# Earlier second modulation and gate products inside attention, with new PSUM bank assignments and dense unit order

A Trainium2 kernel in raw Bass, reviewed for correctness before it was run.

## The reference

~~~python
import math
import jax, jax.numpy as jnp
from jax import lax
import numpy as np
D_MODEL = 1024
BATCH = 1
SEQ = 256
DEPTH = 2
HEAD_DIM = 64
A_HEADS = D_MODEL // (4 * HEAD_DIM)
B_HEADS = D_MODEL // (2 * HEAD_DIM)
C_HEADS = D_MODEL // HEAD_DIM
A_QK = A_HEADS * 2 * HEAD_DIM
A_VW = A_HEADS * 2 * HEAD_DIM
B_W = B_HEADS * HEAD_DIM
C_W = C_HEADS * HEAD_DIM
EVEN_SPLITS = (A_QK, 2 * A_QK, 2 * A_QK + A_VW, 2 * A_QK + A_VW + B_W,
               2 * A_QK + A_VW + 2 * B_W, 2 * A_QK + A_VW + 3 * B_W)
EVEN_IN = 2 * A_QK + A_VW + 3 * B_W + B_HEADS
EVEN_OUT = A_VW + B_W
N_GROUPS = 4
N_EXPERTS = 8
TOP_K = 2
D_EXPERT = D_MODEL // 2
ROPE_THETA = 10000.0
Q_BLOCK = 128
RMS_EPS = 1e-6
FORGET_BIAS = 3.0
MAX_POS_OFFSET = 1024
kernel_name = 'hybrid_diff_fox_stickbreak_hmoe'
def rms_norm(x, g):
    xf = x.astype(jnp.float32)
    y = xf * lax.rsqrt(jnp.mean(xf * xf, axis=-1, keepdims=True) + RMS_EPS)
    return (y * g.astype(jnp.float32)).astype(x.dtype)
def rope(x, positions):
    d = x.shape[-1]
    half = d // 2
    inv = ROPE_THETA ** (-2.0 * jnp.arange(half, dtype=jnp.float32) / d)
    ang = positions.astype(jnp.float32)[..., None] * inv
    cos = jnp.cos(ang)[:, :, None, :]
    sin = jnp.sin(ang)[:, :, None, :]
    xf = x.astype(jnp.float32)
    x1, x2 = xf[..., :half], xf[..., half:]
    return jnp.concatenate([x1 * cos - x2 * sin, x2 * cos + x1 * sin], axis=-1).astype(x.dtype)
def causal_mask(i0, i1, strict):
    t = jnp.arange(i0, i1)[:, None]
    s = jnp.arange(i1)[None, :]
    return (t > s) if strict else (t >= s)
def sweep_query_blocks(block_fn, seq):
    return jnp.concatenate([block_fn(i0, i0 + Q_BLOCK) for i0 in range(0, seq, Q_BLOCK)], axis=1)
def diff_fox_mixer(h, positions, w_in, b_f, qn_a, kn_a, lam, subln_g, qn_b, kn_b, w_out, layer_idx):
    bsz, seq, _ = h.shape
    scale = HEAD_DIM ** -0.5
    proj = h @ w_in
    qa, ka, va, qb, kb, vb, fb = jnp.split(proj, list(EVEN_SPLITS), axis=-1)
    qa = rope(rms_norm(qa.reshape(bsz, seq, 2 * A_HEADS, HEAD_DIM), qn_a), positions)
    ka = rope(rms_norm(ka.reshape(bsz, seq, 2 * A_HEADS, HEAD_DIM), kn_a), positions)
    qa = qa.reshape(bsz, seq, A_HEADS, 2, HEAD_DIM)
    ka = ka.reshape(bsz, seq, A_HEADS, 2, HEAD_DIM)
    va = va.reshape(bsz, seq, A_HEADS, 2 * HEAD_DIM)
    lambda_init = 0.8 - 0.6 * math.exp(-0.3 * layer_idx)
    lam32 = lam.astype(jnp.float32)
    lam_full = (jnp.exp(jnp.sum(lam32[0] * lam32[1])) - jnp.exp(jnp.sum(lam32[2] * lam32[3]))
                + lambda_init)
    def diff_block(i0, i1):
        s = jnp.einsum('bqhcd,bkhcd->bhcqk', qa[:, i0:i1], ka[:, :i1]).astype(jnp.float32) * scale
        p = jax.nn.softmax(jnp.where(causal_mask(i0, i1, False), s, -jnp.inf), axis=-1)
        w = (p[:, :, 0] - lam_full * p[:, :, 1]).astype(va.dtype)
        return jnp.einsum('bhqk,bkhe->bqhe', w, va[:, :i1])
    o_a = sweep_query_blocks(diff_block, seq)
    o_a = rms_norm(o_a, subln_g) * (1.0 - lambda_init)
    qb = rms_norm(qb.reshape(bsz, seq, B_HEADS, HEAD_DIM), qn_b)
    kb = rms_norm(kb.reshape(bsz, seq, B_HEADS, HEAD_DIM), kn_b)
    vb = vb.reshape(bsz, seq, B_HEADS, HEAD_DIM)
    log_f = jax.nn.log_sigmoid((fb + b_f).astype(jnp.float32))
    cum_f = jnp.transpose(jnp.cumsum(log_f, axis=1), (0, 2, 1))
    def fox_block(i0, i1):
        s = (jnp.einsum('bqhd,bkhd->bhqk', qb[:, i0:i1], kb[:, :i1]).astype(jnp.float32) * scale
             + (cum_f[:, :, i0:i1, None] - cum_f[:, :, None, :i1]))
        p = jax.nn.softmax(jnp.where(causal_mask(i0, i1, False), s, -jnp.inf), axis=-1)
        return jnp.einsum('bhqk,bkhd->bqhd', p.astype(vb.dtype), vb[:, :i1])
    o_b = sweep_query_blocks(fox_block, seq)
    o = jnp.concatenate([o_a.reshape(bsz, seq, A_VW), o_b.reshape(bsz, seq, B_W)], axis=-1)
    return o @ w_out
def stick_breaking_mixer(h, w_in, w_out):
    bsz, seq, _ = h.shape
    scale = HEAD_DIM ** -0.5
    q, k, v = jnp.split(h @ w_in, 3, axis=-1)
    q = q.reshape(bsz, seq, C_HEADS, HEAD_DIM)
    k = k.reshape(bsz, seq, C_HEADS, HEAD_DIM)
    v = v.reshape(bsz, seq, C_HEADS, HEAD_DIM)
    def sb_block(i0, i1):
        z = jnp.einsum('bqhd,bkhd->bhqk', q[:, i0:i1], k[:, :i1]).astype(jnp.float32) * scale
        mask = causal_mask(i0, i1, True)
        log_beta = jax.nn.log_sigmoid(z)
        log_keep = jnp.where(mask, jax.nn.log_sigmoid(-z), 0.0)
        later = lax.cumsum(log_keep, axis=3, reverse=True) - log_keep
        a = jnp.where(mask, jnp.exp(log_beta + later), 0.0).astype(v.dtype)
        return jnp.einsum('bhqk,bkhd->bqhd', a, v[:, :i1])
    o = sweep_query_blocks(sb_block, seq)
    return o.reshape(bsz, seq, C_W) @ w_out
def hier_moe(h, w_gr, b_gr, w_er, b_er, w1, w3, w2):
    bsz, seq, d = h.shape
    hf = h.reshape(bsz * seq, d)
    g_prob = jax.nn.softmax((hf @ w_gr + b_gr).astype(jnp.float32), axis=-1)
    g_w, g_idx = lax.top_k(g_prob, 1)
    g_onehot = jax.nn.one_hot(g_idx[:, 0], N_GROUPS, dtype=jnp.float32)
    e_all = (jnp.einsum('nd,gde->nge', hf, w_er) + b_er).astype(jnp.float32)
    e_logits = jnp.einsum('nge,ng->ne', e_all, g_onehot)
    e_w, e_idx = lax.top_k(jax.nn.softmax(e_logits, axis=-1), TOP_K)
    e_w = e_w / jnp.sum(e_w, axis=-1, keepdims=True)
    within = jnp.einsum('nk,nke->ne', e_w, jax.nn.one_hot(e_idx, N_EXPERTS, dtype=jnp.float32))
    gate = ((g_onehot * g_w)[:, :, None] * within[:, None, :]).astype(h.dtype)
    y = jnp.zeros_like(hf)
    for g in range(N_GROUPS):
        hid = (jax.nn.silu(jnp.einsum('nd,edf->nef', hf, w1[g]))
               * jnp.einsum('nd,edf->nef', hf, w3[g]))
        y = y + jnp.einsum('nef,efd->nd', hid * gate[:, g, :, None], w2[g])
    return y.reshape(bsz, seq, d)
def setup_inputs(seed: int = 0) -> dict:
    key = jax.random.key(seed)
    ks = jax.random.split(key, 32)
    f32 = jnp.float32
    def nrm(k, shape, s):
        return jax.random.normal(k, shape, f32) * s
    n_even = (DEPTH + 1) // 2
    n_odd = DEPTH // 2
    D = D_MODEL
    positions = (jnp.arange(SEQ, dtype=jnp.int32)[None, :]
                 + jax.random.randint(ks[2], (BATCH, 1), 0, MAX_POS_OFFSET, dtype=jnp.int32))
    return {
        'x': nrm(ks[0], (BATCH, SEQ, D), 1.0),
        'c': nrm(ks[1], (BATCH, D), 1.0),
        'positions': positions,
        'mod_w': nrm(ks[3], (DEPTH, D, 6 * D), 0.5 * D ** -0.5),
        'mod_b': nrm(ks[4], (DEPTH, 6 * D), 0.02),
        'norm1_g': 1.0 + nrm(ks[5], (DEPTH, D), 0.02),
        'norm2_g': 1.0 + nrm(ks[6], (DEPTH, D), 0.02),
        'ev_w_in': nrm(ks[7], (n_even, D, EVEN_IN), D ** -0.5),
        'ev_b_f': FORGET_BIAS + nrm(ks[8], (n_even, B_HEADS), 0.5),
        'ev_qn_a': 1.0 + nrm(ks[9], (n_even, HEAD_DIM), 0.02),
        'ev_kn_a': 1.0 + nrm(ks[10], (n_even, HEAD_DIM), 0.02),
        'ev_lam': nrm(ks[11], (n_even, 4, HEAD_DIM), 0.1),
        'ev_subln_g': 1.0 + nrm(ks[12], (n_even, 2 * HEAD_DIM), 0.02),
        'ev_qn_b': 1.0 + nrm(ks[13], (n_even, HEAD_DIM), 0.02),
        'ev_kn_b': 1.0 + nrm(ks[14], (n_even, HEAD_DIM), 0.02),
        'ev_w_out': nrm(ks[15], (n_even, EVEN_OUT, D), EVEN_OUT ** -0.5),
        'od_w_in': nrm(ks[16], (n_odd, D, 3 * C_W), D ** -0.5),
        'od_w_out': nrm(ks[17], (n_odd, C_W, D), C_W ** -0.5),
        'moe_w_gr': nrm(ks[18], (DEPTH, D, N_GROUPS), D ** -0.5),
        'moe_b_gr': nrm(ks[19], (DEPTH, N_GROUPS), 0.01),
        'moe_w_er': nrm(ks[20], (DEPTH, N_GROUPS, D, N_EXPERTS), D ** -0.5),
        'moe_b_er': nrm(ks[21], (DEPTH, N_GROUPS, N_EXPERTS), 0.01),
        'moe_w1': nrm(ks[22], (DEPTH, N_GROUPS, N_EXPERTS, D, D_EXPERT), D ** -0.5),
        'moe_w3': nrm(ks[23], (DEPTH, N_GROUPS, N_EXPERTS, D, D_EXPERT), D ** -0.5),
        'moe_w2': nrm(ks[24], (DEPTH, N_GROUPS, N_EXPERTS, D_EXPERT, D), D_EXPERT ** -0.5),
    }
def reference(x, c, positions, mod_w, mod_b, norm1_g, norm2_g, ev_w_in, ev_b_f, ev_qn_a, ev_kn_a,
              ev_lam, ev_subln_g, ev_qn_b, ev_kn_b, ev_w_out, od_w_in, od_w_out, moe_w_gr, moe_b_gr,
              moe_w_er, moe_b_er, moe_w1, moe_w3, moe_w2):
    c_act = jax.nn.silu(c)
    for l in range(DEPTH):
        mod = c_act @ mod_w[l] + mod_b[l]
        shift1, scale1, gate1, shift2, scale2, gate2 = [m[:, None, :] for m in jnp.split(mod, 6, axis=-1)]
        h = rms_norm(x, norm1_g[l]) * (1.0 + scale1) + shift1
        if l % 2 == 0:
            e = l // 2
            mix = diff_fox_mixer(h, positions, ev_w_in[e], ev_b_f[e], ev_qn_a[e], ev_kn_a[e], ev_lam[e],
                                 ev_subln_g[e], ev_qn_b[e], ev_kn_b[e], ev_w_out[e], l)
        else:
            o = l // 2
            mix = stick_breaking_mixer(h, od_w_in[o], od_w_out[o])
        x = x + gate1 * mix
        h = rms_norm(x, norm2_g[l]) * (1.0 + scale2) + shift2
        x = x + gate2 * hier_moe(h, moe_w_gr[l], moe_b_gr[l], moe_w_er[l], moe_b_er[l],
                                 moe_w1[l], moe_w3[l], moe_w2[l])
    return x
_drawn_inputs = setup_inputs
def setup_inputs(seed=0):
    import zlib
    import numpy as np
    out = dict(_drawn_inputs(seed))
    spreads = {}
    factors = {'norm1_g': 6.726,
     'norm2_g': 3.399,
     'ev_qn_a': 8.0,
     'ev_kn_a': 8.0,
     'ev_lam': 2.701,
     'ev_subln_g': 8.0,
     'ev_qn_b': 8.0,
     'ev_kn_b': 8.0,
     'moe_b_gr': 8.0,
     'moe_b_er': 6.251}
    for name, (base, spread) in spreads.items():
        noise = np.random.default_rng([zlib.crc32(name.encode()), seed]).standard_normal(out[name].shape)
        drawn = base * np.exp(spread * noise) if base else spread * noise
        out[name] = __import__('jax').numpy.asarray(drawn.astype(out[name].dtype))
    for name, factor in factors.items():
        out[name] = (out[name] * factor).astype(out[name].dtype)
    return out
~~~

## The kernel before

This version passed the check below.

Parts that the change does not touch are left out, as marked.

~~~python
import math
from contextlib import ExitStack
import numpy as np
import concourse.bass as bass
from concourse import mybir
ALU = mybir.AluOpType
ACT = mybir.ActivationFunctionType
F32 = mybir.dt.float32
I32 = mybir.dt.int32
AX_X = mybir.AxisListType.X
P = 128
D = 1024
T = 256
TT = T // P
KC = D // P
DEPTH = 2
HD = 64
NHH = 16
GROUPS = 4
EXPERTS = 8
NE = GROUPS * EXPERTS
LOGITS = GROUPS + NE
FE = D // 2
FC = FE // P
SEATS = 32
ROUNDS = T // SEATS
QUADS = NE // 4
COL = 512
RING = 6
IN_UNITS = 6
OUT_UNITS = D // COL
FIRST, GATE1, SECOND, GATE2, NEXT = range(5)
MOD_ROWS = ((0, 1), (2,), (3, 4), (5,), (0, 1))
MOD_UNITS = (4, 2, 4, 2, 4)
LAST_DENSE = [("out", 0), ("out", 1), (GATE2, 0), (GATE2, 1)]
DENSE_ORDER = [[(FIRST, e) for e in range(4)] + [("in", 0), (GATE1, 0), ("in", 1), (GATE1, 1)] +
               [("in", u) for u in range(2, 6)] + [(NEXT, 0), (NEXT, 1), (NEXT, 2), (SECOND, 0), (SECOND, 1), (SECOND, 2),
                                                   (SECOND, 3), (NEXT, 3)] + LAST_DENSE,
               [("in", 0), (GATE1, 0), (GATE1, 1), ("in", 1), (SECOND, 0), ("in", 2), (SECOND, 1), (SECOND, 2),
                (SECOND, 3), ("in", 3), ("in", 4), ("in", 5)] + LAST_DENSE]
DENSE_UNITS = [len(order) for order in DENSE_ORDER]
MOD_AT = [[[order.index((g, e)) for e in range(MOD_UNITS[g]) if (g, e) in order] for g in range(5)]
          for order in DENSE_ORDER]
IN_AT = [[order.index(("in", u)) for u in range(IN_UNITS)] for order in DENSE_ORDER]
OUT_AT = [[order.index(("out", u)) for u in range(OUT_UNITS)] for order in DENSE_ORDER]
BY_DVE = [[kind in ((GATE1, SECOND) if l else (NEXT,)) for kind, _ in DENSE_ORDER[l]] for l in range(DEPTH)]
PE_UNITS = [DENSE_UNITS[l] - sum(BY_DVE[l]) for l in range(DEPTH)]
EARLY_ITEMS = TT * IN_UNITS // 2
LATE_PARTS = [{0: [(6, 0), (6, 1)], 1: [(7, 0), (7, 1)], 2: [(8, 0), (8, 1)], 3: [(9, 0), (9, 1)],
               4: [(10, 0)], 5: [(10, 1)], 6: [(11, 0)], 7: [(11, 1)]},
              {step: [(6 + step // 2, step % 2)] for step in range(12)}]
def finished(l, step):
    return [i for i, part in LATE_PARTS[l].get(step, []) if part == 1]
EXPERT_SLOTS = RING + 2
PAIR_UNITS = 24
LAST_PAIR = QUADS // 2 - 1
ALONE = (6, 7)
LAST_UNITS = list(range(12)) + [u for u in range(12) if u not in ALONE]
LAG = (2, 3)
SECOND_AT = 8
SMALL_LOADS_AT = 4
LATE_LOADS_AT = 11
ALONE_AT = 1
APART_AT = (2, 7)
SECOND_PART_AT = (14, 12)
SECOND_COLS_AT = (15, 14)
ADD_SUMS_AT = (17, 12)
NEXT_SUMS = {0: 2, 1: 2, 2: 2, 3: 2, 4: 2, 5: 1, 6: 1, 14: 1, 15: 1}
NEXT_LAST = 4 * MOD_UNITS[NEXT] - sum(NEXT_SUMS.values())
PARTS = ({FIRST: 1, GATE1: 3, SECOND: 4, GATE2: 7}, {FIRST: 5, SECOND: 8, GATE2: 10})
HT_STEPS = 12
O_SQUARE_AT = 11
COPY_FIRST_FROM = 10
O_READY_AT = (13, 12)
O_TURN_AT = (14, 13)
O_OUT_AT = (15, 14)
QUAD_UNITS = 12
EXPERT_UNITS = QUAD_UNITS * QUADS
LAYER_UNITS = PE_UNITS[0] + EXPERT_UNITS
ATT = P + T
SCALE = HD ** -0.5
EPS = 1e-6
FAR = -1e30
ROPE_THETA = 10000.0
TWO_PI_A = 6.28125
TWO_PI_B = 2.0 ** -10 + 2.0 ** -11 + 2.0 ** -12 + 2.0 ** -13 + 2.0 ** -14 + 2.0 ** -15 + 2.0 ** -16
TWO_PI_C = float(2 * math.pi - TWO_PI_A - TWO_PI_B)
ROUNDER = 1.5 * 2.0 ** 23
PI_BELOW = 3.1415925
EXP_AND_LN = "natural_log_exp_and_others"
# ... lines 91 to 109 left out
DENSE_AT, EXPERT_AT = plan_slots()
SPARE = T
# ... lines 112 to 127 left out
PAIR_FILLS = 16 * PAIR_UNITS // EXPERT_SLOTS
# ... lines 129 to 137 left out
def allocate(nc, ctx):
    m = Machine()
    def sb(name, shape, dt=F32):
        return ctx.enter_context(nc.sbuf_tensor(name, shape, dt))
    def sem(name):
        return ctx.enter_context(nc.semaphore(name))
    m.bank = [ctx.enter_context(nc.psum_tensor(f"bank{i}", [P, COL], F32)) for i in range(8)]
# ... lines 145 to 175 left out
    m.apart = [m.att[:, 0:2 * D], m.region[:, 5 * D + SPARE:7 * D + SPARE]]
    m.part = m.region[:, 6 * D:6 * D + COL]
    m.cos, m.sin = (m.region[:, 6 * D + COL + 64 * i:6 * D + COL + 64 * (i + 1)].rearrange("p (t e) -> p t e", t=TT)
                    for i in range(2))
# ... lines 180 to 219 left out
    m.rstd = sb("rstd", [P, 8])
    m.low = sb("low", [P, NHH, TT])
    m.row_sum = sb("row_sum", [P, NHH, TT])
    m.row_inv = sb("row_inv", [P, NHH, TT])
    m.r_w = sb("r_w", [P, DEPTH, KC, LOGITS])
    m.r_b = sb("r_b", [1, DEPTH, LOGITS])
# ... lines 226 to 241 left out
    m.mod_used = sem("mod_used")
    m.got = {n: sem(f"got_{n}") for n in ("x", "c", "small", "mod_cols", "late_cols", "gate_b", "router")}
    m.stored = sem("stored")
    m.dve_step = sem("dve_step")
    m.act_step = sem("act_step")
    m.pool_step = sem("pool_step")
    names = """consts eps_ready gate_b_clear f_clear f_pick_ready f_turned f_copied rows_ready c_act_done c_ready part_ready gates_summed cols_summed sums_added cols_made cols_ready row_made row_ready
        rstd_done h0_ready h1_ready hT_turned hT_dve hT_act
        proj_done proj_copied var8_ready rstd8_done qk_normed qk_turned qk_copied f_out f_abs f_exp f_ln f_ready cum_done cum_copied
        ang_ready trig_done lam_ready lam_exp
        scored sc_moved sc_ready prob_done w_ready p_turned pT_copied pv_done o_squared o_ready oT_turned oT_copied
        out_done out_moved x_added carry_ready sb_soft sb_arg sb_exp sb_masked
        x_placed routed r_arg_ready r_exp h_chunked sent_ready ranked over_ready y_ready y1_ready"""
# ... lines 255 to 290 left out
def program_sync(sp, m, a, out):
# ... lines 292 to 303 left out
    def dense_slot(l, u, slot):
        view = {"in": slot_wide, FIRST: slot_rows, SECOND: slot_rows, NEXT: slot_rows}.get(DENSE_ORDER[l][u][0], slot_tall)
        return view(m, slot)
    def alone_load(l):
        sp.dma_start(unit_tile(m.alone[:, :], ALONE[0]), expert_unit(m, a, l, QUADS - 1, ALONE[0])).then_inc(
            m.alone_full, 16)
    for l in range(DEPTH):
        g0 = l * LAYER_UNITS + PE_UNITS[l]
        for u in range(DENSE_UNITS[l]):
            if l and u <= RING:
                i = EXPERT_UNITS - len(ALONE) - EXPERT_SLOTS + (u + 1 if u else 0)
                sp.wait_ge(m.ring_used, released(l - 1, i))
            elif u >= RING:
                wait_dense(sp, m, l, u - RING)
            slot = DENSE_AT[l][u][0]
# ... lines 319 to 334 left out
        for i in range(PAIR_UNITS):
            if i < RING:
                wait_dense(sp, m, l, DENSE_UNITS[l] - RING + i)
            elif i == RING:
                sp.wait_ge(m.s["x_added"], TT * (2 * l + 1))
            elif i == RING + 1:
                sp.wait_ge(m.s["h_chunked"], TT * (l + 1))
                sp.wait_ge(m.s["x_placed"], l + 1)
# ... lines 343 to 373 left out
        for i in range(PAIR_UNITS * LAST_PAIR, EXPERT_UNITS - len(ALONE)):
            sp.wait_ge(m.ring_used, released(l, i - EXPERT_SLOTS))
            expert_load(i, i // QUAD_UNITS, unit_at(i), i // QUAD_UNITS == QUADS - 1)
    rows = out.rearrange("b (t p) d -> p (b t) d", p=P)
    for i in range(OUT_UNITS * TT):
        half, t = divmod(i, TT)
        cols = slice(half * COL, (half + 1) * COL)
        sp.wait_ge(m.s["y1_ready" if t else "y_ready"], half + 1)
        sp.dma_start(rows[:, t, cols], m.x[:, t, cols]).then_inc(m.stored, 16)
    sp.wait_ge(m.stored, 16 * OUT_UNITS * TT)
IN_ORDER = [[0, 1, 2, 3, 4, 5], [0, 2, 4, 1, 3, 5]]
def program_pool(pool, m):
# ... lines 386 to 426 left out
    for b in range(2):
        mask(m.head_row, [[-1, 8], [0, P]], 1, ALU.not_equal, 1.0, base=-64 * b).then_inc(
            step if b == 0 else m.s["rows_ready"], 1)
        pool.wait_ge(step, 17)
    pool.wait_ge(m.s["sc_moved"], NHH)
    pool.memset(m.carry[:, :], 1.0).then_inc(step, 1)
    pool.wait_ge(step, 18)
    for lo, base in ((0, -1), (P, P - 1), (2 * P, -1)):
        mask(m.carry[:, lo:lo + P], [[-1, P]], 1, ALU.is_gt, 0.0, base=base).then_inc(m.s["carry_ready"], 1)
    for hh in range(NHH):
        pool.wait_ge(m.s["sb_exp"], hh + 1)
        pool.tensor_tensor(m.pr[hh % 2][:, :], m.pr[hh % 2][:, :], m.strict[:, :], ALU.mult).then_inc(
            m.s["sb_masked"], 1)
CONSTS = 1 + HD // 2 + 3 + 4 + 2 + 4 + 2
def spread(ap, rows=P):
    return ap.partition_broadcast(rows)
def first_loads(act, m, a):
    act.dma_start(m.x[:, :, :], a["x"].rearrange("b (t p) d -> p (b t) d", p=P)).then_inc(m.got["x"], 16)
    load_mod_cols(act, m, a, 0, FIRST, m.got["mod_cols"])
def small_loads(sp, m, a):
    got = m.got["small"]
# ... lines 448 to 455 left out
    sp.wait_ge(m.s["f_clear"], 1)
    sp.dma_start(m.f_wide[:, :, 0:8], w_in[:, :, IN_UNITS * COL:IN_UNITS * COL + 8]).then_inc(got, 16)
def router_loads(eng, m, a):
    for l in range(DEPTH):
# ... lines 460 to 474 left out
def load_mod_cols(eng, m, a, l, group, got):
    lo, second = MOD_ROWS[group][0], int(group == SECOND)
    b = a["mod_b"][l].rearrange("(r p k) -> p r k", r=6, k=KC)
    eng.dma_start(m.mod_b[:, l, lo:lo + 2, :], b[:, lo:lo + 2, :]).then_inc(got, 16)
    g = a["norm2_g" if second else "norm1_g"][l].rearrange("(p k) -> p k", k=KC)
    eng.dma_start(m.norm_g[:, second, l, :], g).then_inc(got, 16)
LATE_COLS = ((0, SECOND), (1, FIRST), (1, SECOND))
GATE_B_LOADS = 4
SMALL_LOADS = 9
ROUTER_LOADS = DEPTH * (GROUPS + 3)
def program_tensor(pe, m):
    s, bank = m.s, m.bank
    def full(l, u):
        slot, count = DENSE_AT[l][u]
        pe.wait_ge(m.ring_full[slot], 16 * count)
        return slot
    def mod_products(l, group, e):
        slot = full(l, MOD_AT[l][group][e])
        if group == SECOND and e == 0:
            pe.wait_ge(s["proj_copied"], TT * IN_UNITS * (l + 1))
        if group == GATE2 and e == 0:
            pe.wait_ge(s["cols_ready"], 3 + l)
        out, rows = bank[mod_bank(group)], KC // MOD_UNITS[group]
        w = (slot_rows if rows == 2 else slot_tall)(m, slot)
        for k in range(rows * e, rows * e + rows):
            for i in range(8 // rows):
                j, first, end = (i, k == 0, k == KC - 1) if rows == 2 else (2 * (k % 2) + i, k < 2, k >= KC - 2)
                last = pe.matmul(out[32 * j:32 * j + 32, :], m.c_wide[:, k, :],
                                 w[:, k - rows * e, i * COL:(i + 1) * COL],
                                 start=first, stop=end, skip_group_check=True, tile_position=(0, 32 * j))
        last.then_inc(m.ring_used, 1)
    def keep_clock(b, n):
        for i in range(n):
            pe.matmul(bank[b][:, 0:T], m.ones[:, 0:P], m.ones[:, :], start=True, stop=True, skip_group_check=True)
    def add_sums(l):
        pe.wait_ge(s["cols_summed"], l + 1)
        pe.wait_ge(s["proj_copied"], TT * IN_UNITS * (l + 1))
        if l == 0:
            pe.wait_ge(s["cols_ready"], 2)
        out = bank[mod_bank(SECOND)]
        for j in range(4):
            i, half = divmod(j, 2)
            last = pe.matmul(out[32 * j:32 * j + 32, :], m.ones[:, 0:32], m.cols_sum[i][:, half * COL:(half + 1) * COL],
                             start=True, stop=True, skip_group_check=True, tile_position=(0, 32 * j))
        last.then_inc(s["sums_added"], 1)
    def mod_cols(l, group):
        b = bank[cols_bank(l, group)]
        pe.wait_ge(s["part_ready"], PARTS[l][group])
        for k in range(KC):
            for half in range(2):
                last = pe.matmul(b[64 * half:64 * half + 64, 2 * k:2 * k + 2], m.part[:, 64 * k:64 * k + 64],
                                 m.hot[:, half:4:2], start=True, stop=True, skip_group_check=True,
                                 tile_position=(0, 64 * half))
        last.then_inc(s["cols_made"], 1)
    def mod_row(l, group, half):
# ... lines 530 to 534 left out
        if group == GATE1 and half == 1:
            pe.wait_ge(s["row_ready"], 4 * l + 1)
        picked, rows = (m.ones[:, 0:P], m.gate_sum[:, half * COL:(half + 1) * COL]) if by_dve else (m.pick[:, half, :], m.part[:, :])
        pe.matmul(bank[row_bank(group, half)][:, :], picked, rows, start=True, stop=True).then_inc(s["row_made"], 1)
    def turn_tokens(n):
        for t in range(TT):
# ... lines 541 to 572 left out
    def project_item(l, i, parts=(0, 1)):
        u, half = divmod(i, 2)
        slot = DENSE_AT[l][IN_AT[l][u]][0]
        done = TT * IN_UNITS * l
        if 0 in parts:
            full(l, IN_AT[l][u])
            if i >= EARLY_ITEMS + 2:
                pe.wait_ge(s["proj_copied"], done + i - 1)
            elif i >= 4:
                pe.wait_ge(s["proj_copied"], done + i - 3)
        w = slot_wide(m, slot)
        if l == 1 and u % 3 < 2:
# ... lines 585 to 593 left out
    def turn_qk(j):
        pe.wait_ge(s["qk_normed"], j + 1)
        if j >= 4:
            pe.wait_ge(s["qk_copied"], j)
        elif j >= 2:
            pe.wait_ge(s["qk_copied"], j - 1)
        for c in range(4):
# ... lines 601 to 603 left out
    def project_early(l):
        for i in range(EARLY_ITEMS):
# ... lines 606 to 614 left out
            if l == 0 and i in (1, 3):
                mod_products(l, GATE1, i // 2)
    def scores(l, hh):
        c, a = hh % 8 // 2, 2 * (hh // 8)
        fox = l == 0 and hh >= 8
        if hh == 0:
            pe.wait_ge(s["proj_copied"], TT * IN_UNITS * l + EARLY_ITEMS)
            if l == 0:
                pe.wait_ge(s["qk_copied"], 4)
        if hh == 8:
            pe.wait_ge(s["proj_copied"], TT * IN_UNITS * l + EARLY_ITEMS + 4)
            if l == 0:
                pe.wait_ge(s["qk_copied"], 8)
                pe.wait_ge(s["cum_copied"], 2)
                pe.wait_ge(s["rows_ready"], 2)
        if hh >= 2:
            pe.wait_ge(s["sc_moved"] if l == 0 else s["sb_arg"], hh)
        last = {}
        for t, lo, n in ((0, 0, P), (1, P, T)):
            for half in range(2):
                rows = slice(64 * half, 64 * half + 64)
                last[half] = pe.matmul(bank[half][:, lo:lo + n], m.qk[rows, a, c, t * P:(t + 1) * P],
                                       m.qk[rows, a + 1, c, 0:n], start=True, stop=not fox, skip_group_check=True)
            for half in range(2 if fox else 0):
                rows = slice(64 * half, 64 * half + 64)
                last[half] = pe.matmul(bank[half][:, lo:lo + n], m.head_row[rows, hh - 8 + half, :],
                                       m.cum_k[rows, 0:n], start=False, stop=True, skip_group_check=True)
        for half in range(2):
            last[half].then_inc(s["scored"], 1)
# ... lines 644 to 647 left out
            pe.wait_ge(s["row_ready"], 4 * l + 2)
        for i in range(3):
            last = pe.transpose(bank[2][:, i * P:(i + 1) * P], src[:, i * P:(i + 1) * P], m.ident[:, :])
        last.then_inc(s["p_turned"], 1)
    def mix_values(l, w, n):
        pe.wait_ge(s["pT_copied"], n + 1)
        if l == 0 and w < 4:
            out, wide = w * 2 * HD, 2 * HD
        else:
            out, wide = ((w - 4) * HD + COL if l == 0 else w * HD), HD
        half, lo = divmod(out, COL)
        if l == 0 and w == 0:
            pe.wait_ge(s["cum_copied"], 2)
        if half == 1 and lo == 0:
            pe.wait_ge(s["proj_copied"], TT * IN_UNITS * (l + 1))
        pT = m.pT[w % 2]
        o0, o1 = (bank[o_bank(half, t)][:, lo:lo + wide] for t in range(TT))
        v0, v1 = (m.v[:, t, out:out + wide] for t in range(TT))
        pe.matmul(o0, pT[:, 0:P], v0, start=True, stop=True, skip_group_check=True)
        pe.matmul(o1, pT[:, P:2 * P], v0, start=True, stop=False, skip_group_check=True)
        pe.matmul(o1, pT[:, 2 * P:3 * P], v1, start=False, stop=True, skip_group_check=True).then_inc(
            s["pv_done"], 1)
    def turn_half(l, half):
        for t in range(TT):
            pe.wait_ge(s["o_ready"], 2 * TT * l + TT * half + t + 1)
            o = m.normed[t][:, :] if l == 0 and half == 0 else m.h[:, t, half * COL:(half + 1) * COL]
            for c in range(4):
                last = pe.transpose(bank[o_bank(half, t)][:, c * P:(c + 1) * P], o[:, c * P:(c + 1) * P],
                                    m.ident[:, :])
            last.then_inc(s["oT_turned"], 1)
    def project_out(l, half, i):
# ... lines 679 to 690 left out
    def attend(l):
        for step in range(NHH + LAG[l] + 1):
            if step < NHH and step % 2 == 0:
                scores(l, step)
            hh = step - LAG[l]
            w = weights_of(l, hh)
            if w is not None:
                n = 12 * l + w
                if l == 1:
                    pe.wait_ge(s["sb_masked"], w + 1)
                elif w < 4:
                    pe.wait_ge(s["w_ready"], 2 * (w + 1))
                else:
                    pe.wait_ge(s["prob_done"], 2 * (hh + 1))
                turn_weights(l, w, m.pr[0 if l == 0 and w < 4 else hh % 2], n)
            w = weights_of(l, hh - 1)
            if w is not None:
                mix_values(l, w, 12 * l + w)
            for i, part in LATE_PARTS[l].get(step, []):
                project_item(l, i, (part,))
            if step < 2:
                mod_row(l, GATE1, step)
            if l == 0 and SECOND_AT <= step < SECOND_AT + 4:
                mod_products(l, SECOND, step - SECOND_AT)
            if step == ADD_SUMS_AT[l]:
                add_sums(l)
            if step == SECOND_COLS_AT[l]:
                mod_cols(l, SECOND)
            if l == 0 and 2 <= step < 6:
                turn_qk(step + 2)
            if step == O_TURN_AT[l]:
                turn_half(l, 0)
            if O_OUT_AT[l] <= step < O_OUT_AT[l] + 4:
                project_out(l, 0, step - O_OUT_AT[l])
        turn_half(l, 1)
        for i in range(4):
            project_out(l, 1, i)
            if l == 0 and i == 0:
                mod_cols(1, FIRST)
    def route(l):
        mod_row(l, GATE2, 0)
        pe.wait_ge(m.got["router"], 16 * ROUTER_LOADS)
        for t in range(TT):
            for done in ("hT_act", "hT_dve"):
                pe.wait_ge(s[done], HT_STEPS * l + 4 * (t + 2))
            b = bank[0][:, LOGITS * t:LOGITS * (t + 1)]
            for k in range(KC):
                pe.matmul(b, m.hT[:, k, t * P:(t + 1) * P], m.r_w[:, l, k, :], start=(k == 0), stop=False)
            last = pe.matmul(b, m.ones[0:1, 0:P], m.r_b[0:1, l, :], start=False, stop=True)
        last.then_inc(s["routed"], 1)
        mod_row(l, GATE2, 1)
        for b in range(4, 8):
            half, t = divmod(b - 4, 2)
# ... lines 744 to 754 left out
    def quad_of_experts(e, n, seats_made, weights, landed, used, halves=False, end=None):
# ... lines 756 to 784 left out
        for c in range(FC):
            if halves and c % 2 == 0:
# ... lines 787 to 789 left out
                landed(9 + c)
            elif c == 0:
                for j in range(4):
                    landed(8 + j)
# ... lines 794 to 811 left out
    def experts(l):
# ... lines 813 to 815 left out
        def two_quads(d, last):
            for par in range(2):
# ... lines 818 to 826 left out
                def landed(u):
                    if not (final and u in ALONE):
                        i = place(u)
                        pe.wait_ge(m.ring_full[expert_slot(l, i)], expert_fill(l, i) + PAIR_FILLS * d)
                    elif u == ALONE[0]:
                        pe.wait_ge(m.alone_full, 16 * (l + 1))
                    else:
# ... lines 834 to 857 left out
    for l in range(DEPTH):
        if l == 0:
            for e in range(3):
                mod_products(0, FIRST, e)
                if e < 2:
                    keep_clock(2, 3 + e)
            turn_tokens(0)
            mod_products(0, FIRST, 3)
            keep_clock(2, 1)
            mod_cols(0, FIRST)
            keep_clock(2, 5)
        else:
            keep_clock(2, 10)
            turn_tokens(2 * l)
            keep_clock(2, 2)
        for done in ("hT_act", "hT_dve"):
            pe.wait_ge(s[done], HT_STEPS * l + 4)
        project_early(l)
        attend(l)
        for e in range(2):
            mod_products(l, GATE2, e)
        turn_tokens(2 * l + 1)
        route(l)
        experts(l)
def proj_bank(i):
    return (0, 1, 3, 4)[i % 4] if i < EARLY_ITEMS else 3 + i % 2
def turn_bank(j):
    return 5 + j % 2 if j < 4 else 5
def o_bank(half, t):
    return 6 + t if half == 0 else 4 + t
def out_bank(half, i):
    return 6 + i % 2 if half == 0 or i < 2 else i - 2
def mod_bank(group):
    return (0, 2, 3, 3)[group]
def cols_bank(l, group):
    return 1 if l == 0 and group == FIRST else 3
def modulation(m, n):
    return (m.next_scale, m.next_shift) if n == 2 else (m.scale, m.shift)
def row_bank(group, half):
    return 2 if group == GATE1 else 2 + half
def weights_of(l, hh):
    if not 0 <= hh < NHH:
        return None
    if l == 1:
        return hh
    return hh - 4 if hh >= 8 else hh // 2 if hh % 2 else None
def by_part(ap):
    return ap.rearrange("a (q k) -> a q k", k=KC)
def by_chunk(ap):
    return ap.rearrange("a (k q) -> a q k", k=KC)
def turned_pieces(m, n, ks):
# ... lines 909 to 917 left out
def wait_item(eng, m, done, l, u, t):
    if t == 0:
        eng.wait_ge(done, IN_UNITS * l + u + 1)
    else:
        wait_dense(eng, m, l, IN_AT[l][u])
def program_scalar(act, m, a):
# ... lines 924 to 948 left out
    def modulate(n):
        act.wait_ge(s["cols_ready"], n + 1)
        scale, shift = modulation(m, n)
        for out, k, t in turned_pieces(m, n, range(4)):
# ... lines 953 to 955 left out
    def copy_row(l, i):
        act.wait_ge(s["row_made"], 4 * l + i + 1)
        group, half = GATE1 if i < 2 else GATE2, i % 2
        row = m.gate1 if i < 2 else m.gate2
        act.copy(row[:, half * COL:(half + 1) * COL], bank[row_bank(group, half)][:, :]).then_inc(s["row_ready"], 1)
    def copy_item(l, i):
# ... lines 962 to 964 left out
        if u % 3 == 2:
            act.copy(m.v[:, half, group * COL:(group + 1) * COL], b[:, :]).then_inc(s["proj_copied"], 1)
        elif l == 0:
            j = 4 * group + i % EARLY_ITEMS
            if j >= 2:
                act.wait_ge(s["qk_normed"], j - 1)
            act.copy(m.raw[j % 2][:, :], b[:, :]).then_inc(s["proj_copied"], 1)
        else:
            out = m.qk[:, 2 * group + u % 3, 2 * half:2 * half + 2, :]
            act.copy(out, b[:, :].rearrange("p (c t) -> p c t", c=2)).then_inc(s["proj_copied"], 1)
    def root8(n):
        act.wait_ge(s["var8_ready"], n + 1)
# ... lines 977 to 1021 left out
    def attend_even():
        for step in range(NHH + LAG[0]):
            late_item(0, step)
            if step >= COPY_FIRST_FROM:
                copy_weights(0, step)
            if step < NHH:
                act.wait_ge(s["sc_ready"], step + 1)
                if step >= 2:
                    if step <= 9 and step % 2:
                        act.wait_ge(s["w_ready"], 2 * (step // 2))
                    elif step <= 9:
                        act.wait_ge(s["p_turned"], min(step // 2, 4))
                    else:
# ... lines 1035 to 1047 left out
    def attend_odd():
        for step in range(NHH + LAG[1]):
            late_item(1, step)
            if step < NHH:
                b = step % 2
                act.wait_ge(s["scored"], NHH + step + 1)
                if step >= 2:
                    act.wait_ge(s["sb_arg"], step - 1)
# ... lines 1056 to 1058 left out
            hh = step - 1
            if 0 <= hh < NHH:
                act.wait_ge(s["sb_arg"], hh + 1)
                if hh >= 2:
# ... lines 1063 to 1097 left out
    for l in range(DEPTH):
# ... lines 1099 to 1119 left out
        if l + 1 < DEPTH:
            act.wait_ge(s["part_ready"], PARTS[l][GATE2])
            load_gate_b(act, m, a, l + 1)
        experts(l)
# ... lines 1124 to 1133 left out
def program_vector(dve, m):
# ... lines 1135 to 1138 left out
    def angles():
# ... lines 1140 to 1143 left out
        link(ts(turns, turns, -ROUNDER, None, ALU.add))
        for part in (TWO_PI_A, TWO_PI_B, TWO_PI_C):
            link(stt(ang, turns, -part, ang, ALU.mult, ALU.add))
        link(ts(t, ang, -1.0, None, ALU.mult))
        link(tt(t, t, ang, ALU.max))
        ts(r, t, -1.0, math.pi / 2, ALU.mult, ALU.add).then_inc(s["ang_ready"], 1)
        ts(ang, ang, PI_BELOW, -PI_BELOW, ALU.min, ALU.max).then_inc(s["ang_ready"], 1)
    def lambdas():
        link(tt(m.lam_t[:, :, :], m.lam_in[:, 0:4:2, :], m.lam_in[:, 1:4:2, :], ALU.mult))
        dve.tensor_reduce(m.lam_s[:, 0:2], m.lam_t[:, :, :], AX_X, ALU.add).then_inc(s["lam_ready"], 1)
        dve.wait_ge(s["lam_exp"], 1)
        init = 0.8 - 0.6 * math.exp(-0.3 * 0)
        link(stt(m.lam_s[:, 0:1], m.lam_s[:, 3:4], -init, m.lam_s[:, 2:3], ALU.add, ALU.subtract))
    def mod_part(l, group):
        if l == 1 and group in (FIRST, SECOND):
            dve.wait_ge(s["sums_added"], 1 + (group == SECOND))
        else:
            wait_dense(dve, m, l, MOD_AT[l][group][-1])
        out, b = m.part, bank[3 if l == 1 else mod_bank(group)]
        if group == FIRST:
            dve.wait_ge(s["cols_made"], 2 * l)
        elif group == SECOND:
            dve.wait_ge(s["row_made"], 4 * l + 2)
        else:
            dve.wait_ge(s["cols_made"], 1 if group == GATE1 else 3 + l)
        if group in (FIRST, SECOND):
            dve.tensor_copy(out[:, :].rearrange("p (k q) -> p k q", k=KC),
                            b[:, :].rearrange("p (q k) -> p k q", k=KC)).then_inc(s["part_ready"], 1)
            return
        dve.wait_ge(m.got["gate_b"], 16 * GATE_B_LOADS * (l + 1))
        for lo in (0, 64):
            if (lo == 0) == (group == GATE1):
                ins = tt(out[lo:lo + 64, :], b[lo:lo + 64, :], m.gate_b[lo:lo + 64, :], ALU.add)
            else:
                ins = dve.tensor_copy(out[lo:lo + 64, :], b[lo:lo + 64, :])
            ins.then_inc(s["part_ready"], 1)
    def sum_mods(l, group, e):
# ... lines 1181 to 1183 left out
        for i in range(4):
# ... lines 1185 to 1197 left out
            dve.wait_ge(m.mod_used, dense_done(l, u)[1])
        if group == SECOND and e == 3:
            dve.sem_inc(s["cols_summed"], 1)
    def sum_next(j, n):
# ... lines 1202 to 1218 left out
    def add_gate_bias(l):
# ... lines 1220 to 1224 left out
        dve.sem_inc(s["gates_summed"], 1)
    def mod_cols(l, group):
        dve.wait_ge(s["cols_made"], 2 * l + 1 + (group == SECOND))
        first = l == 0 and group == FIRST
        dve.wait_ge(m.got["mod_cols" if first else "late_cols"], 16 * 2 * (1 if first else len(LATE_COLS)))
        shift, scale = MOD_ROWS[group]
        made = bank[cols_bank(l, group)][:, 0:2 * KC].rearrange("p (k i) -> p k i", i=2)
        out, out_shift = modulation(m, 2 * l + (group == SECOND))
        link(stt(out[:, :], made[:, :, 1], 1.0, m.mod_b[:, l, scale, :], ALU.add, ALU.add))
        link(tt(out[:, :], out[:, :], m.norm_g[:, int(group == SECOND), l, :], ALU.mult))
        tt(out_shift[:, :], made[:, :, 0], m.mod_b[:, l, shift, :], ALU.add).then_inc(s["cols_ready"], 1)
        dve.wait_ge(s["cols_ready"], 2 * l + 1 + (group == SECOND))
    def norm_first_tile(n):
        dve.wait_ge(s["rstd_done"], n + 1)
# ... lines 1239 to 1265 left out
    def norm_qk(i):
        raw, t, which = m.raw[i % 2], i % TT, i // TT
        tmp, out = m.tmp, m.normed[i % 2]
        dve.wait_ge(s["proj_copied"], (i if i < 4 else i + EARLY_ITEMS - 4) + 1)
        link(tt(tmp[:, :], raw[:, :], raw[:, :], ALU.mult))
        dve.tensor_reduce(m.sq_sum[:, :], heads(tmp[:, :], 8), AX_X, ALU.add).then_inc(s["var8_ready"], 1)
# ... lines 1272 to 1296 left out
    def soften(hh):
# ... lines 1298 to 1301 left out
        if hh < 8:
            tt(sc[:, :], b[:, 0:ATT], m.causal[:, :], ALU.add).then_inc(s["sc_moved"], 1)
        else:
            stt(sc[:, 0:P], b[:, 0:P], m.cum_q[:, 0, hh - 8:hh - 7], m.causal[:, 0:P], ALU.add, ALU.add).then_inc(
                chain.sem, 1)
            chain.n += 1
            stt(sc[:, P:ATT], b[:, P:ATT], m.cum_q[:, 1, hh - 8:hh - 7], m.causal[:, P:ATT], ALU.add,
                ALU.add).then_inc(s["sc_moved"], 1)
            dve.wait_ge(chain.sem, chain.n)
        dve.wait_ge(s["sc_moved"], hh + 1)
        link(dve.tensor_reduce(m.low[:, hh, 0:1], sc[:, 0:P], AX_X, ALU.max))
        link(dve.tensor_reduce(m.low[:, hh, 1:2], sc[:, P:ATT], AX_X, ALU.max))
        ts(m.low[:, hh, :], m.low[:, hh, :], -SCALE, None, ALU.mult).then_inc(s["sc_ready"], 1)
    def subtract_parts(w):
        hh = 2 * w + 1
        dve.wait_ge(s["prob_done"], 2 * (hh + 1))
        link(dve.reciprocal(m.row_inv[:, hh - 1:hh + 1, :], m.row_sum[:, hh - 1:hh + 1, :]))
        link(ts(m.row_inv[:, hh, :], m.row_inv[:, hh, :], m.lam_s[:, 0:1], None, ALU.mult))
        for t, lo, n in ((0, 0, P), (1, P, T)):
            p0, p1 = m.pr[0][:, lo:lo + n], m.pr[1][:, lo:lo + n]
            link(ts(p1, p1, m.row_inv[:, hh, t:t + 1], None, ALU.mult))
            stt(p0, p0, m.row_inv[:, hh - 1, t:t + 1], p1, ALU.mult, ALU.add).then_inc(s["w_ready"], 1)
    def attend_even():
        summed = 0
        for step in range(NHH):
            soften(step)
            if step == SECOND_PART_AT[0]:
                mod_part(0, SECOND)
            if step >= 2 and step % 2 == 0 and step <= 8:
                subtract_parts(step // 2 - 1)
            if 1 <= step <= 4:
                norm_qk(step + 3)
            if step == O_SQUARE_AT + 1:
                sum_squares()
            if step == O_READY_AT[0]:
                norm_heads()
            sum_next(summed, NEXT_SUMS.get(step, 0))
            summed += NEXT_SUMS.get(step, 0)
        mod_cols(0, SECOND)
        sum_next(summed, NEXT_LAST)
        dve.sem_inc(s["cols_summed"], 1)
        for i in range(2):
            add_out(0, 0, i)
        mod_part(1, FIRST)
        add_out(0, 0, 2)
        dve.wait_ge(s["prob_done"], 2 * NHH)
        link(dve.reciprocal(m.row_inv[:, 8:16, :], m.row_sum[:, 8:16, :]))
        dve.wait_ge(s["pv_done"], 12)
        for t in range(TT):
            tt(heads(m.h[:, t, COL:D], 8), heads(bank[o_bank(1, t)][:, :], 8), wide(m.row_inv[:, 8:16, t], HD),
               ALU.mult).then_inc(s["o_ready"], 1)
        add_out(0, 0, 3)
        mod_cols(1, FIRST)
    def sum_squares():
        for t in range(TT):
# ... lines 1357 to 1371 left out
        dve.wait_ge(s["sb_soft"], hh + 1)
        link(ts(keep, z, -SCALE, 0.0, ALU.mult, ALU.min))
        link(tt(keep, keep, sp, ALU.subtract))
        link(dve.tensor_tensor_scan(backwards(kept), backwards(m.carry[:, :]), backwards(keep), 0.0,
                                    ALU.mult, ALU.add))
        if hh >= 2:
            dve.wait_ge(s["sb_exp"], hh - 1)
        stt(arg, z, SCALE, kept, ALU.mult, ALU.add).then_inc(s["sb_arg"], 1)
        dve.wait_ge(s["sb_arg"], hh + 1)
    def attend_odd():
        dve.wait_ge(s["carry_ready"], 3)
        for step in range(NHH):
            break_stick(step)
            if step == SECOND_PART_AT[1]:
                mod_part(1, SECOND)
            if step == O_READY_AT[1]:
                copy_out(0)
        mod_cols(1, SECOND)
        add_first_half(1)
        copy_out(1)
        add_out(1, 0, 3)
    def copy_out(half):
        dve.wait_ge(s["pv_done"], 12 + 8 * (half + 1))
        for t in range(TT):
            dve.tensor_copy(m.h[:, t, half * COL:(half + 1) * COL], bank[o_bank(half, t)][:, :]).then_inc(
                s["o_ready"], 1)
    def wait_out(l, half, i):
        if i < 3:
            dve.wait_ge(s["out_done"], 6 * l + 3 * half + i + 1)
        else:
            wait_dense(dve, m, l, OUT_AT[l][half])
    def add_out(l, half, i):
        t, u = divmod(i, OUT_UNITS)
# ... lines 1405 to 1417 left out
    def add_attention(l):
# ... lines 1419 to 1422 left out
        norm_first_tile(2 * l + 1)
        mod_part(l, GATE2)
        modulate(2 * l + 1)
    def first_of(x, best, n, out, tmp):
# ... lines 1427 to 1499 left out
    def experts(l):
# ... lines 1501 to 1515 left out
        for half in range(OUT_UNITS):
            dve.wait_ge(m.moe[l, "end"], half + 1)
            for t in range(TT if l + 1 < DEPTH else 1):
                ins = dve.tensor_copy(m.x[:, t, half * COL:(half + 1) * COL], bank[4 + 2 * half + t][:, :])
                if l + 1 == DEPTH:
                    ins.then_inc(s["y_ready"], 1)
                elif half == OUT_UNITS - 1:
                    ins.then_inc(s["x_added"], 1)
                else:
# ... lines 1525 to 1530 left out
    for l in range(DEPTH):
        norm_first_tile(2 * l)
        if l == 0:
            mod_part(0, FIRST)
            mod_cols(0, FIRST)
        modulate(2 * l)
        if l == 0:
# ... lines 1538 to 1550 left out
        else:
# ... lines 1552 to 1554 left out
            for e in range(4):
                sum_mods(1, SECOND, e)
            attend_odd()
        add_attention(l)
# ... lines 1559 to 1579 left out
_INS = ['x', 'c', 'positions', 'mod_w', 'mod_b', 'norm1_g', 'norm2_g', 'ev_w_in', 'ev_b_f', 'ev_qn_a', 'ev_kn_a',
        'ev_lam', 'ev_subln_g', 'ev_qn_b', 'ev_kn_b', 'ev_w_out', 'od_w_in', 'od_w_out', 'moe_w_gr', 'moe_b_gr',
        'moe_w_er', 'moe_b_er', 'moe_w1', 'moe_w3', 'moe_w2']
_OUTS = [((1, T, D), 'float32')]
def kernel(**inputs):
# ... lines 1585 to 1590 left out
    for name in _INS:
        arr = _np.ascontiguousarray(inputs[name])
        arrays[f"in_{name}_dram"] = arr
        args[name] = nc.dram_tensor(f"in_{name}_dram", arr.shape, _mybir.dt.from_np(arr.dtype),
                                    kind="ExternalInput").ap()
    shape, dtype = _OUTS[0]
    out = nc.dram_tensor("out_0_dram", shape, _mybir.dt.from_np(_np.dtype(dtype)), kind="ExternalOutput").ap()
# ... lines 1598 to 1601 left out
~~~

## The change

The change takes modulation work off the tail of each attention phase. The GATE2 units are loaded before the output projection units, and their products run inside the attention steps. The SECOND part and columns are also made several steps earlier. To free bank 3 for this, the next layer's FIRST sums and columns move to banks 0 and 1, and layer 1's SECOND work moves to bank 5, with the semaphore waits adjusted to match.

~~~diff
--- before.py
+++ after.py
@@ -31,9 +31,9 @@
 OUT_UNITS = D // COL
 FIRST, GATE1, SECOND, GATE2, NEXT = range(5)
 MOD_ROWS = ((0, 1), (2,), (3, 4), (5,), (0, 1))
 MOD_UNITS = (4, 2, 4, 2, 4)
-LAST_DENSE = [("out", 0), ("out", 1), (GATE2, 0), (GATE2, 1)]
+LAST_DENSE = [(GATE2, 0), (GATE2, 1), ("out", 0), ("out", 1)]
 DENSE_ORDER = [[(FIRST, e) for e in range(4)] + [("in", 0), (GATE1, 0), ("in", 1), (GATE1, 1)] +
                [("in", u) for u in range(2, 6)] + [(NEXT, 0), (NEXT, 1), (NEXT, 2), (SECOND, 0), (SECOND, 1), (SECOND, 2),
                                                    (SECOND, 3), (NEXT, 3)] + LAST_DENSE,
                [("in", 0), (GATE1, 0), (GATE1, 1), ("in", 1), (SECOND, 0), ("in", 2), (SECOND, 1), (SECOND, 2),
@@ -61,11 +61,12 @@
 SMALL_LOADS_AT = 4
 LATE_LOADS_AT = 11
 ALONE_AT = 1
 APART_AT = (2, 7)
-SECOND_PART_AT = (14, 12)
-SECOND_COLS_AT = (15, 14)
-ADD_SUMS_AT = (17, 12)
+SECOND_PART_AT = (12, 2)
+SECOND_COLS_AT = (13, 4)
+ADD_SUMS_AT = (17, 1)
+GATE2_AT = ({14: (0,), 15: (1,)}, {13: (0, 1)})
 NEXT_SUMS = {0: 2, 1: 2, 2: 2, 3: 2, 4: 2, 5: 1, 6: 1, 14: 1, 15: 1}
 NEXT_LAST = 4 * MOD_UNITS[NEXT] - sum(NEXT_SUMS.values())
 PARTS = ({FIRST: 1, GATE1: 3, SECOND: 4, GATE2: 7}, {FIRST: 5, SECOND: 8, GATE2: 10})
 HT_STEPS = 12
@@ -491,11 +492,13 @@
     def mod_products(l, group, e):
         slot = full(l, MOD_AT[l][group][e])
         if group == SECOND and e == 0:
             pe.wait_ge(s["proj_copied"], TT * IN_UNITS * (l + 1))
-        if group == GATE2 and e == 0:
-            pe.wait_ge(s["cols_ready"], 3 + l)
-        out, rows = bank[mod_bank(group)], KC // MOD_UNITS[group]
+        if group == GATE2 and e == 0 and l == 0:
+            pe.wait_ge(s["cols_ready"], 2)
+        elif group == GATE2 and e == 0:
+            pe.wait_ge(s["proj_copied"], TT * IN_UNITS * (l + 1))
+        out, rows = bank[mod_bank(l, group)], KC // MOD_UNITS[group]
         w = (slot_rows if rows == 2 else slot_tall)(m, slot)
         for k in range(rows * e, rows * e + rows):
             for i in range(8 // rows):
                 j, first, end = (i, k == 0, k == KC - 1) if rows == 2 else (2 * (k % 2) + i, k < 2, k >= KC - 2)
@@ -507,12 +510,11 @@
         for i in range(n):
             pe.matmul(bank[b][:, 0:T], m.ones[:, 0:P], m.ones[:, :], start=True, stop=True, skip_group_check=True)
     def add_sums(l):
         pe.wait_ge(s["cols_summed"], l + 1)
-        pe.wait_ge(s["proj_copied"], TT * IN_UNITS * (l + 1))
         if l == 0:
-            pe.wait_ge(s["cols_ready"], 2)
-        out = bank[mod_bank(SECOND)]
+            pe.wait_ge(s["sc_moved"], NHH)
+        out = bank[0 if l == 0 else mod_bank(l, SECOND)]
         for j in range(4):
             i, half = divmod(j, 2)
             last = pe.matmul(out[32 * j:32 * j + 32, :], m.ones[:, 0:32], m.cols_sum[i][:, half * COL:(half + 1) * COL],
                              start=True, stop=True, skip_group_check=True, tile_position=(0, 32 * j))
@@ -659,8 +661,10 @@
         if l == 0 and w == 0:
             pe.wait_ge(s["cum_copied"], 2)
         if half == 1 and lo == 0:
             pe.wait_ge(s["proj_copied"], TT * IN_UNITS * (l + 1))
+            if l == 1:
+                pe.wait_ge(s["cols_ready"], 4)
         pT = m.pT[w % 2]
         o0, o1 = (bank[o_bank(half, t)][:, lo:lo + wide] for t in range(TT))
         v0, v1 = (m.v[:, t, out:out + wide] for t in range(TT))
         pe.matmul(o0, pT[:, 0:P], v0, start=True, stop=True, skip_group_check=True)
@@ -717,10 +721,14 @@
             if step == SECOND_COLS_AT[l]:
                 mod_cols(l, SECOND)
             if l == 0 and 2 <= step < 6:
                 turn_qk(step + 2)
+            for e in GATE2_AT[l].get(step, ())[:1]:
+                mod_products(l, GATE2, e)
             if step == O_TURN_AT[l]:
                 turn_half(l, 0)
+            for e in GATE2_AT[l].get(step, ())[1:]:
+                mod_products(l, GATE2, e)
             if O_OUT_AT[l] <= step < O_OUT_AT[l] + 4:
                 project_out(l, 0, step - O_OUT_AT[l])
         turn_half(l, 1)
         for i in range(4):
@@ -873,10 +881,8 @@
         for done in ("hT_act", "hT_dve"):
             pe.wait_ge(s[done], HT_STEPS * l + 4)
         project_early(l)
         attend(l)
-        for e in range(2):
-            mod_products(l, GATE2, e)
         turn_tokens(2 * l + 1)
         route(l)
         experts(l)
 def proj_bank(i):
@@ -886,12 +892,12 @@
 def o_bank(half, t):
     return 6 + t if half == 0 else 4 + t
 def out_bank(half, i):
     return 6 + i % 2 if half == 0 or i < 2 else i - 2
-def mod_bank(group):
-    return (0, 2, 3, 3)[group]
+def mod_bank(l, group):
+    return (0, 2, 5 if l else 3, 3)[group]
 def cols_bank(l, group):
-    return 1 if l == 0 and group == FIRST else 3
+    return mod_bank(l, group) if group == SECOND else 1
 def modulation(m, n):
     return (m.next_scale, m.next_shift) if n == 2 else (m.scale, m.shift)
 def row_bank(group, half):
     return 2 if group == GATE1 else 2 + half
@@ -1158,9 +1164,9 @@
         if l == 1 and group in (FIRST, SECOND):
             dve.wait_ge(s["sums_added"], 1 + (group == SECOND))
         else:
             wait_dense(dve, m, l, MOD_AT[l][group][-1])
-        out, b = m.part, bank[3 if l == 1 else mod_bank(group)]
+        out, b = m.part, bank[mod_bank(l, group)]
         if group == FIRST:
             dve.wait_ge(s["cols_made"], 2 * l)
         elif group == SECOND:
             dve.wait_ge(s["row_made"], 4 * l + 2)
@@ -1326,8 +1332,10 @@
         for step in range(NHH):
             soften(step)
             if step == SECOND_PART_AT[0]:
                 mod_part(0, SECOND)
+            if step == SECOND_COLS_AT[0]:
+                mod_cols(0, SECOND)
             if step >= 2 and step % 2 == 0 and step <= 8:
                 subtract_parts(step // 2 - 1)
             if 1 <= step <= 4:
                 norm_qk(step + 3)
@@ -1336,9 +1344,8 @@
             if step == O_READY_AT[0]:
                 norm_heads()
             sum_next(summed, NEXT_SUMS.get(step, 0))
             summed += NEXT_SUMS.get(step, 0)
-        mod_cols(0, SECOND)
         sum_next(summed, NEXT_LAST)
         dve.sem_inc(s["cols_summed"], 1)
         for i in range(2):
             add_out(0, 0, i)
@@ -1383,11 +1390,12 @@
         for step in range(NHH):
             break_stick(step)
             if step == SECOND_PART_AT[1]:
                 mod_part(1, SECOND)
+            if step == SECOND_COLS_AT[1]:
+                mod_cols(1, SECOND)
             if step == O_READY_AT[1]:
                 copy_out(0)
-        mod_cols(1, SECOND)
         add_first_half(1)
         copy_out(1)
         add_out(1, 0, 3)
     def copy_out(half):
~~~

## The check

The check is the build for the chip, then a run in the instruction-level simulator with its race detector on. The run must end, and the outputs must be finite and agree with the reference within bounds. The ways it can end:

A. it passes
B. a data race: two accesses to the same memory (SBUF, PSUM or DRAM) that nothing orders, a PSUM bank conflict among them
C. a semaphore race: a wait that different increments can meet, or an increment or clear that is not ordered with a wait and can change what the wait sees
D. deadlock or hang: instructions wait on each other for ever, whether the build finds the cycle, the simulator stops, or the run times out
E. NaN or inf turns up in an output or on the way
F. wrong values: finite, but they differ from the reference by more than the check allows
G. a read of memory that was never written or still holds another tile's data, or an access out of bounds
H. the build refuses the kernel: no space, an operand or instruction that the hardware rules do not allow, or a check of the builder such as low-precision accumulation
I. the chip stops the program with an error

## The review, before the run

**Dense order against use (safe).** In layer 0 the tail units are GATE2 20 and 21, then out 22 and 23. The tensor engine runs GATE2 at steps 14 and 15. Out unit 0 is released by `project_out(0, 0, 3)` at step 18 and out unit 1 at the end. In layer 1 both GATE2 units run at step 13 and output starts at 14. The `ring_used` increments therefore still follow `DENSE_ORDER`. Unit 20 replaces unit 14 (NEXT2), whose sums end by vector step 6. Unit 21 replaces SECOND0, used at step 8.

**Bank 3, layer 0 (safe).** SECOND products are read by `mod_part(0, SECOND)` at step 12, and columns are written after `part_ready` 4. GATE2 waits for `cols_ready` 2 before overwriting them.

**Deadlock at the new places (none found).**
- Layer 0: vector step 13 waits for `cols_made` 2, issued at tensor step 13. That step needs `prob_done` 24, hence `sc_ready` 12, already given.
- Layer 1: `add_sums(1)` at step 1 waits for `cols_summed` 2, which the vector engine gives before `attend_odd`. `mod_part` at step 2 needs `row_made` 6, reached at tensor step 1. `mod_cols` at step 4 comes after scores 4 and 5, so `break_stick(4)` can run first.

**Counts (safe).** `cols_made` and `cols_ready` still run 1 to 4 in the same order. `part_ready` still matches `PARTS`: 1, 3, 4, 5, 7, 8, 10.

**Bank 5, layer 1 (safe).** Sums, part and columns use it in steps 1 to 4. `mix_values` reaches its upper half at step 12, behind the new `pe.wait_ge(s["cols_ready"], 4)`. Earlier expert outputs in bank 5 were read before the tokens of this layer were made.

**Scale and shift (safe).** Pair n=1 is rewritten long after `modulate(0)`. Pair n=2 uses `next_scale`. Pair n=3 is written after `modulate(1)`.

**Bank 0 (safe).** `add_sums(0)` waits for `sc_moved` 16, so all scores are out. `mod_part(1, FIRST)` reads bank 0, and the tensor engine waits for `part_ready` 5 in `mod_cols(1, FIRST)`. That comes before `project_out(0, 1, 2)`, which `out_bank` also places in bank 0.

**Bank 1 (least trusted).** `cols_bank(1, FIRST)` was 3 and is now 1. The tensor engine writes these columns after `project_out(0, 1, 0)`. It then goes on to items 1, 2 and 3, and `out_bank(1, 3)` is `3 - 2 = 1`, so the last item overwrites the bank holding the columns. The vector engine reads them in its `mod_cols(1, FIRST)`, placed after `add_out(0, 0, 3)`, and signals the end of the read with `cols_ready` 3.

Previously `pe.wait_ge(s["cols_ready"], 3 + l)` protected the columns in bank 3 before GATE2 overwrote them. The new GATE2 wait is only for 2, earlier, and no visible tensor wait asks for 3 before item 3.

The body of `project_out` is not shown. Banks 6 and 7 need an `out_moved` wait for half 1, items 0 and 1. The latest of those is satisfied by `add_out(0, 0, 3)`, which precedes the column read. Items 2 and 3 use banks 0 and 1, apparently so that they need no such wait. The old code needed none there either, since the scores were already ordered through `prob_done`. The oT copies appear to run on the scalar engine and give no order with this vector read.

Timing probably favours the read: three small vector operations against eight 512-column matmuls of items 1 and 2. So the values would likely be right, but nothing orders the accesses. The Trainium skill's "PSUM — Partial Sum Buffer" page says a tensor write and a vector read in one bank and quadrant must be guarded by semaphores. Only a hidden wait in `project_out` on a later vector step would close this.

**Shapes and numerics.** Operands and accumulation order are unchanged. `mod_part`, `add_sums` and `mod_cols` agree on the bank in every (layer, group) case.

Chances: A 22%, B 68%, C 1%, D 4%, E 0.5%, F 2.5%, G 1%, H 0.8%, I 0.2%.

Forecast: B

## The result

The version failed with a data race.

~~~text
PsumBankConflict: PSUM bank conflict (core 0): DVE READ(bank1) and the earlier PE WRITE(bank1) both use PSUM bank 1, partitions 0-31, and nothing orders them: the earlier instruction is PE instruction #493 and engine DVE is only synchronized with PE instructions through #483. Two engines may not access one 2048-byte PSUM bank within the same 32-partition quadrant at the same time, reads included and whether or not their bytes overlap (here partitions 0-127 on PE and 0-127 on DVE): the bank is one single-ported RAM per partition and the hardware does not arbitrate. On trn2 the NEFF runs to completion and NRT reports TRAINIUM_NC_ERROR_TYPE_PSUM_COLLISION (NRT_EXEC_COMPLETED_WITH_ERR, code 1004), a colliding read can return corrupted data and a colliding Activation or DVE write is mostly dropped; measured for every pairing of a PE write, an Activation read or write and a DVE read or write in one block, clean across quadrants and across banks. Order the two with a semaphore wait, or put them on different banks. (neuron-cc's scheduler fences such pairs, in a pass concourse does not run; Tile serializes the accesses to each PSUM bank.)
Prior Instruction I-1613 :  PE Matmult out=[dt.float32@bank1_set:[[512, 128], [1, 512]]] in=[dt.float32@ring_set+22016:[[24576, 128], [1, 512]], dt.float32@tokens_set+3456:[[4096, 128], [1, 128]]] start_tensor_calc=False stop_tensor_calc=False tile_size=(128, 128) tile_position=(0, 0) 
Current Instruction I-5158 : DVE TensorScalarPtr wait:S[got_late_cols]>=96 out=[dt.float32@next_scale_set:[[8, 128], [1, 8]]] in=[dt.float32@bank1_set+1:[[512, 128], [2, 8]], 1, dt.float32@mod_b_set+56:[[96, 128], [1, 8]]] op0=AluOpType.add reverse0=False op1=AluOpType.add reverse1=False apply_transpose=False is_tensor_scalar_addr=False is_scalar_tensor_tensor=True is_tensor_tensor_scan=False negate_second_output=False  update:S[dve_step]++1
~~~

## The repair

A later version passed the same check. Against the failing version:

~~~diff
--- before.py
+++ after.py
@@ -890,19 +890,19 @@
 def turn_bank(j):
     return 5 + j % 2 if j < 4 else 5
 def o_bank(half, t):
     return 6 + t if half == 0 else 4 + t
 def out_bank(half, i):
     return 6 + i % 2 if half == 0 or i < 2 else i - 2
 def mod_bank(l, group):
     return (0, 2, 5 if l else 3, 3)[group]
 def cols_bank(l, group):
-    return mod_bank(l, group) if group == SECOND else 1
+    return mod_bank(l, group) if group == SECOND else 1 + l
 def modulation(m, n):
     return (m.next_scale, m.next_shift) if n == 2 else (m.scale, m.shift)
 def row_bank(group, half):
     return 2 if group == GATE1 else 2 + half
 def weights_of(l, hh):
     if not 0 <= hh < NHH:
         return None
     if l == 1:
         return hh
~~~

## Why

Two PSUM users were given bank 1 in the same stretch of code, and no wait stands between them.

The line at fault is in `cols_bank`: `return mod_bank(l, group) if group == SECOND else 1`. Before the change, layer 1's FIRST columns went to bank 3. Now they go to bank 1. `out_bank`, unchanged, returns `i - 2` for half 1 and `i >= 2`, so `project_out(0, 1, 3)` also writes bank 1.

Order on the tensor engine, at the end of `attend(0)`:
1. `project_out(0, 1, 0)`.
2. `mod_cols(1, FIRST)`, which writes the columns into bank 1 and signals `cols_made` 3.
3. `project_out(0, 1, 1)`, then items 2 and 3. Item 3 writes all 512 columns of bank 1.

Order on the vector engine, at the end of `attend_even`:
1. `add_out(0, 0, 3)`.
2. `mod_cols(1, FIRST)`, which waits for `cols_made` 3 (2·1 + 1 + 0), reads bank 1 and signals `cols_ready` 3.

`cols_made` 3 proves that step 2 of the tensor engine is done. It says nothing about step 3. In the other direction no visible tensor wait asks for `cols_ready` 3 before item 3.

The message names exactly this pair. The read writes `next_scale_set` and takes `bank1_set+1` with step 2 and count 8, which is `made[:, :, 1]`. Its `mod_b_set+56` in rows of 96 is layer 1, row 1 (48 + 8), the scale row of FIRST. Its `got_late_cols` wait of 96 is 16·2·3. The write is a 512-column matmul into bank 1 from the ring and `tokens_set`, in the middle of an accumulation, as an output projection would be. The vector engine is synchronized through #483 and the write is #493. That fits #483 being the last matmul of the columns and #493 lying in item 3, but the body of `project_out` is left out, so the count is not settled.

In the old code the columns lay in bank 3. No output item of half 1 uses that bank (6, 7, 0, 1). Its next writer, the GATE2 products, waited for `cols_ready` of `3 + l`. The change moved GATE2 into the attention steps, so bank 3 holds its sums by then and the columns had to leave. Their new bank is one that `out_bank` also gives to item 3 of half 1.

The repair returns `1 + l`, so layer 1's FIRST columns go to bank 2, and layer 0's stay in bank 1. It is a cure: the two accesses no longer share a bank.

Bank 2 is free at that time. Its last contents before that are the turned weights, and `mix_values` waits for each `pT_copied` before the output of half 1. Its next visible writer is `mod_row(0, GATE2, 0)` in `route`, whose sums come from `m.part`. The vector engine makes those in `mod_part(0, GATE2)`, after its column read. The tensor wait there is among the left-out lines; the repaired version's pass supports it.

No other line of the failing change was touched by the repair: the dense order, `GATE2_AT`, bank 5 for SECOND and the sums in bank 0 all stayed. A wait for `cols_ready` 3 before item 3 would also order the pair; not run.

The message lists the tensor write as the earlier access. If that is the simulated order, item 3 had already begun to overwrite the columns. The check stopped there, so no output values show it.

## On a chip

It can do harm; whether it does in a given run depends on timing. The Trainium skill's "PSUM — Partial Sum Buffer" page says that a tensor write and a vector read in one bank and quadrant at once raise `PSUM_COLLISION` and can give the read wrong data. By the code, a read that comes after item 3 has finished would put projection results into `next_scale` with no collision at all; no chip run is shown.

## The review in hindsight

The forecast was right, and the review named the pair of accesses the tool reports. The step that decided it was evaluating both bank functions for the same phase: `out_bank(1, 3)` is `3 - 2 = 1`, and `cols_bank(1, FIRST)` "was 3 and is now 1". It then looked for the wait that used to protect the columns and saw that the new GATE2 wait is only for 2.

One statement is weak: "Timing probably favours the read". It compared three vector operations with eight matmuls, without counting the `add_out(0, 0, 3)` that stands ahead of the read in the vector program. The tool lists the tensor write as the earlier access, which speaks against that guess and against the conclusion that "the values would likely be right". It did not affect the letter, since the review rested that on the missing order.

## What to carry to other kernels

When a change moves a PSUM result to another bank, evaluate every bank-choosing function with real arguments for the phase in which that result is alive, and list the writers that follow it in the tensor engine's order. A semaphore that says the producer is done does not hold back the next writer of the same bank and quadrant; that writer must be ordered after the reader's signal, directly or through a chain of waits, or use a bank or quadrant that is free at that time. When a wait is removed or weakened, name each buffer it protected and check that each has a new guard.
